# A change to a kernel

A Trainium2 kernel in raw Bass for eight cores. Each change is traced through the code before it is run; then its result is given, and at the end why.

## The inputs

From the reference program:

~~~python
D_MODEL = 2048
BATCH = 4
SEQ = 4096
DEPTH = 1
CONV_WIDTH = D_MODEL // 2
CONV_KERNEL = 31
ATTN_WIDTH = D_MODEL - CONV_WIDTH
N_HEADS = 16
HEAD_DIM = ATTN_WIDTH // N_HEADS
MIX_WIDTH = CONV_WIDTH + ATTN_WIDTH
DILATED_PATTERNS = ((128, 1), (512, 4), (2048, 16))
SPLITS = (CONV_WIDTH, CONV_WIDTH, CONV_WIDTH, ATTN_WIDTH, ATTN_WIDTH, ATTN_WIDTH, ATTN_WIDTH)
IN_WIDTH = sum(SPLITS)
SPLIT_POINTS = tuple(int(i) for i in np.cumsum(SPLITS)[:-1])
RMS_EPS = 1e-6
LN_EPS = 1e-5
MASK_VALUE = -1e30
def setup_inputs(seed: int = 0) -> dict:
    key = jax.random.key(seed)
    ks = jax.random.split(key, 13)
    f32 = jnp.float32
    nrm = lambda k, shape, scale: jax.random.normal(k, shape, f32) * scale
    return {
        "x": nrm(ks[0], (BATCH, SEQ, D_MODEL), 1.0),
        "norm_g": 1.0 + nrm(ks[1], (DEPTH, D_MODEL), 0.02),
        "w_in": nrm(ks[2], (DEPTH, D_MODEL, IN_WIDTH), D_MODEL ** -0.5),
        "conv_w": nrm(ks[3], (DEPTH, CONV_KERNEL, CONV_WIDTH), CONV_KERNEL ** -0.5),
        "conv_b": nrm(ks[4], (DEPTH, CONV_WIDTH), 0.01),
        "conv_norm_g": 1.0 + nrm(ks[5], (DEPTH, CONV_WIDTH), 0.02),
        "conv_norm_b": nrm(ks[6], (DEPTH, CONV_WIDTH), 0.01),
        "conv_pw_w": nrm(ks[7], (DEPTH, CONV_WIDTH, CONV_WIDTH), CONV_WIDTH ** -0.5),
        "conv_pw_b": nrm(ks[8], (DEPTH, CONV_WIDTH), 0.01),
        "q_norm_g": 1.0 + nrm(ks[9], (DEPTH, HEAD_DIM), 0.02),
        "k_norm_g": 1.0 + nrm(ks[10], (DEPTH, HEAD_DIM), 0.02),
        "w_out": nrm(ks[11], (DEPTH, MIX_WIDTH, D_MODEL), MIX_WIDTH ** -0.5),
    }
~~~

## The kernel

This version passes the check below. Parts that the changes do not touch are left out, as marked.

~~~python
import numpy as np
import ml_dtypes
from contextlib import ExitStack
import concourse.bass as bass
import concourse.mybir as mybir
from concourse.bass_utils import run_bass_kernel_spmd
F32 = mybir.dt.float32
BF16 = mybir.dt.bfloat16
ALU = mybir.AluOpType
AF = mybir.ActivationFunctionType
D = 2048
S = 4096
NB = 4
TPC = 2048
TB = 1024
IN_W = 7168
COL = dict(val=0, glu=1024, gate=2048, q=3072, k=4096, v=5120, bg=6144)
RMS_EPS = 1e-6
# ... lines 19 to 25 stand in the diff
def in_time(ap):
    return ap.rearrange("p (r j) -> p j r", r=16)
def by_time(ap):
    return ap.rearrange("p (j r) -> p r j", r=16)
def sl(start, count, step=1):
    return slice(start, start + (count - 1) * step + 1, step)
class Signal:
# ... lines 33 to 35 left out
    def tick(self, *key):
        self.n += self.step
        self.values[key] = self.n
        return self.sem, self.step
    def at(self, *key):
        return self.sem, self.known.get(key, 1)
    def now(self):
        return self.sem, self.n
# ... lines 44 to 46 left out
    def make(self, name, step=1):
        s = Signal(self.es.enter_context(self.nc.semaphore(name)), step, self.known.get(name, {}))
        self.all[name] = s
        return s
    def table(self):
        return {n: s.values for n, s in self.all.items()}
class Psum:
# ... lines 54 to 56 left out
        self.before, self.place, self.known = [None] * 8, {}, known
        self.uses = [0] * 12
    def take(self, key, unit):
        banks = (unit,) if unit < 8 else (2 * unit - 16, 2 * unit - 15)
        held = {self.before[b] for b in banks if self.before[b]}
        self.uses[unit] += 1
        self.place[key] = (unit, self.uses[unit])
        for b in banks:
            self.before[b] = self.place[key]
        return [(self.free_sem[u], n) for u, n in sorted(held)]
# ... lines 67 to 70 left out
    def freed(self, key):
        return self.free_sem[self.unit(key)], 1
    def full(self, key):
        unit, n = self.known.get(key, (8, 1))
        return self.full_sem[unit], n
    def done(self, key):
        unit, n = self.known.get(key, (8, 1))
        return self.free_sem[unit], n
# ... lines 79 to 81 left out
    def at(self, name, shape, dt, off):
        self.n += 1
        size = int(np.prod(shape[1:])) * (2 if dt == BF16 else 4)
        end = off + (size + 31) // 32 * 32
        assert end <= SB_END, (name, end)
        return self.nc.alloc_sbuf_tensor_at(f"{name}_{self.n}", list(shape), dt, offset=off), end
def build_once(known, known_units):
    nc = bass.Bass("TRN2", target_bir_lowering=False)
    dt_in = lambda name, shape, dt=F32: nc.dram_tensor(name, list(shape), dt, kind="ExternalInput").ap()
# ... lines 91 to 98 stand in the diff
    flag_d = dt_in("flag", [128, 1])
# ... lines 100 to 110 stand in the diff
    P = Psum(sg, known_units)
    mem = Mem(nc)
    pos = SB_BASE
    def keep(name, shape, dt):
        nonlocal pos
        t, pos = mem.at(name, shape, dt, pos)
        return t
    hTA = keep("hT", [128, 16, TB], BF16)
    wbuf, wpw = [], []
    for i in range(3):
        wpw.append(mem.at(f"wbufpw{i}", [128, 8, 1024], BF16, pos)[0])
        wbuf.append(keep(f"wbuf{i}", [128, 16, 512], BF16))
    hTB = mem.at("hTB", [128, 16, TB], BF16, pos)[0]
# ... lines 124 to 138 stand in the diff
    wkv = wbuf + [wkv3]
    masks = mem.at("masks", [128, 4, 1024], BF16, SB_END - 8192)[0]
    def region(specs, start):
        out, p = {}, start
        for name, count, shape, dt in specs:
            ts = []
            for i in range(count):
                t, p = mem.at(name + (str(i) if count > 1 else ""), shape, dt, p)
                ts.append(t)
            out[name] = ts if count > 1 else ts[0]
        return out, p
    NORM_SPEC = [("xt", 3, [128, D], F32), ("xn", 2, [128, D], BF16), ("gbt", 1, [128, D], F32), ("ss", 2, [128, 1], F32),
                 ("rs", 2, [128, 1], F32)]
    KV_SPEC = [("vnat", 1, [128, 8, 8, 2, 66], BF16), ("ksq", 2, [128, TB], BF16), ("kln", 2, [128, TB], F32),
               ("kTo", 2, [128, TB], BF16)]
# ... lines 154 to 167 stand in the diff
    atb2, pa = region([("vt", 2, [128, NVT, 132], BF16), ("pt", 6, [128, 1024], BF16), ("acc", 4, [128, TB], F32),
                       ("sgb", 2, [128, TB], BF16), ("kTw", 2, [128, 3 * TB], BF16)], pq)
    atb.update(atb2)
    otb, _ = region([("xr", 3, [128, 512], F32), ("ot", 2, [128, 512], F32)], SB_END - 8192 - 10240)
# ... lines 172 to 175 left out
    def bank(b):
        return PP[b // 2][:, (b % 2) * 512:(b % 2) * 512 + 512]
    def bank_bf(b):
        return PPb[b // 2][:, (b % 2) * 1024:(b % 2) * 1024 + 1024].rearrange("p (c t) -> p c t", c=8)
    def pair(key):
        return PP[P.unit(key) - 8]
    consts_in = sg.make("consts_in", 16)
    vec05_made = sg.make("vec05_made")
# ... lines 184 to 196 left out
    v_stored = sg.make("v_stored", 16)
# ... lines 198 to 210 stand in the diff
    var_made = sg.make("var_made")
    rstd_ln = sg.make("rstd_ln")
    rstd_made = sg.make("rstd_made")
    y_centred = sg.make("y_centred")
# ... lines 215 to 220 stand in the diff
    vt_in = [sg.make(f"vt_in{i}", 16) for i in range(2)]
# ... lines 222 to 234 left out
    ot_out = [sg.make(f"ot_out{i}", 16) for i in range(2)]
# ... lines 236 to 242 left out
    def weight(stage, blk, kind, i=0):
# ... lines 244 to 260 left out
    def norm_act(e):
        for it in range(34):
# ... lines 263 to 272 left out
            if it < 32:
# ... lines 274 to 280 left out
                e.activation(out=nb["rs"][i][:], in_=nb["ss"][i][:], func=AF.Ln, bias=RMS_EPS,
                             scale=1.0 / D).then_inc(*s0_ln.tick(it))
# ... lines 283 to 327 left out
        blk = ORDER[i]
# ... lines 329 to 346 left out
        def proj(hp, half):
            key = ("k", blk, hp)
            if half == 0:
                if i == 0 and hp % 4 == 0:
                    e.wait_ge(*kv_w_in[2 + hp // 4].at())
                for s in P.take(key, 8 + hp % 2):
                    e.wait_ge(*s)
            for c in range(16):
                m = e.matmul(pair(key)[:, half * 512:half * 512 + 512], lhsT=wkv[2 + hp // 4][:, c, (hp % 4) * 128:(hp % 4) * 128 + 128],
                             rhs=H[:, c, half * 512:half * 512 + 512], start=(c == 0), stop=(c == 15))
            if half == 1:
                m.then_inc(*P.filled(key))
        proj(0, 0)
        proj(0, 1)
        for hp in range(8):
# ... lines 362 to 374 left out
    def kv_act(e, i, bg):
        blk = ORDER[i]
# ... lines 377 to 390 left out
        for hp in range(8):
# ... lines 392 to 402 left out
            e.activation(out=kvb["kln"][j][:].rearrange("p (j r) -> p j r", r=16), in_=in_time(pair(kn)[:]), func=AF.Ln,
                         bias=RMS_EPS, scale=1.0 / 64).then_inc(*P.freed(kn))
            e.wait_ge(*P.done(kn))
            e.activation(out=kvb["kln"][j][:], in_=kvb["kln"][j][:], func=AF.Exp, scale=-0.5).then_inc(*kexp_made.tick(blk, hp))
    def kv_dve(e, i, bg):
        blk = ORDER[i]
        vnat = kvb["vnat"]
        ones_v = vnat[:].rearrange("p t g h e -> p (t g h) e")[:, :, 64:66]
        if i == 0:
            e.memset(ones_v, 1.0).then_inc(*ones_set.tick(0, 0))
            e.wait_ge(*ones_set.now())
            e.tensor_scalar(out=ones_v, in0=ones_v, scalar1=flag[:, 0:1], scalar2=None, op0=ALU.mult).then_inc(*ones_set.tick(0))
            for _ in range(3):
                next(bg)
        for tt in range(8):
# ... lines 418 to 423 left out
            e.wait_ge(*P.full(key))
            e.tensor_copy(out=vnat[:, tt, 4:8, :, 0:64],
                          in_=bank(P.unit(key)).rearrange("p (g h e) -> p g h e", h=2, e=64)).then_inc(*P.freed(key))
        for hp in range(8):
# ... lines 428 to 432 left out
            elif i:
                e.wait_ge(*k_stored[j].at(ORDER[i - 1], hp + 6))
            e.scalar_tensor_tensor(out=kvb["kTo"][j][:].rearrange("p (j r) -> p j r", r=16), in0=in_time(pair(key)[:]),
# ... lines 436 to 443 stand in the diff
            for _ in range(2):
                next(bg, None)
        for tt in range(8):
            norm_steps(bg, i, tt)
            if i == 2:
                for half in range(2):
                    e.wait_ge(*P.done(("tr", 23, half)))
                e.dma_start(out=h_s[:, 2 * tt:2 * tt + 2], in_=hTB[:, 2 * tt:2 * tt + 2]
                            ).then_inc(*(h_stored.tick() if tt == 7 else h_stored.tick(tt)))
        for cb in range(2):
            e.wait_ge(*P.done(("v", blk, cb, 7)))
            e.wait_ge(*P.done(("v", blk, cb, 6)))
            e.wait_ge(*P.done(("v", blk, cb, 5)))
# ... lines 457 to 460 left out
        for hp in range(8):
            norm_steps(bg, i, 8 + hp)
# ... lines 463 to 468 stand in the diff
                wb, w_ok, n = weight("conv", blk, kind, c // 4)
                e.wait_ge(*w_ok)
                key = (kind, blk, c)
                for s in P.take(key, u):
                    e.wait_ge(*s)
                for half in range(2):
                    for ck in range(16):
                        m = e.matmul(pair(key)[:, half * 512:half * 512 + 512], lhsT=wb[:, ck, (c % 4) * 128:(c % 4) * 128 + 128],
                                     rhs=hTA[:, ck, half * 512:half * 512 + 512], start=(ck == 0), stop=(ck == 15))
                m.then_inc(*P.filled(key))
                w_last[n] = key
        def halo(wi):
            for kind, name, b in (("hv", "val", 4), ("hg", "glu", 5)):
                wb, w_ok, n = weight("conv", blk, name, wi)
                e.wait_ge(*w_ok)
                key = (kind, wi)
                for s in P.take(key, b):
                    e.wait_ge(*s)
                for j in range(4):
                    for ck in range(16):
# ... lines 489 to 535 stand in the diff
                    m = e.matmul(pair(key)[:, half * 512:half * 512 + 512], lhsT=wb[:, ck, (c % 4) * 128:(c % 4) * 128 + 128],
# ... lines 537 to 553 stand in the diff
        if blk == 2:
            e.wait_ge(*v_stored.at(2))
            e.wait_ge(*k_stored[0].at(2, 6))
# ... lines 557 to 705 stand in the diff
            key = ("q", blk, hp)
            if half == 0:
                e.wait_ge(*w_ok)
                for s in P.take(key, 8 + hp % 2):
                    e.wait_ge(*s)
            for c in range(16):
                m = e.matmul(pair(key)[:, half * 512:half * 512 + 512], lhsT=wb[:, c, (hp % 4) * 128:(hp % 4) * 128 + 128],
                             rhs=hTA[:, c, half * 512:half * 512 + 512], start=(c == 0), stop=(c == 15))
# ... lines 714 to 723 stand in the diff
                e.wait_ge(*s)
            e.wait_ge(*qsq_made.at(blk, hp))
            for half in range(2):
# ... lines 727 to 733 stand in the diff
        for hp in range(8):
            key, qn, i = ("q", blk, hp), ("qn", blk, hp), hp % 2
            e.wait_ge(*P.full(key))
            if hp >= 2:
                e.wait_ge(*P.full(("qn", blk, hp - 2)))
            e.activation(out=qb["qsq"][i][:], in_=pair(key)[:], func=AF.Square).then_inc(*qsq_made.tick(blk, hp))
            e.wait_ge(*P.full(qn))
            if hp >= 2:
                e.wait_ge(*P.done(("q", blk, hp - 2)))
            e.activation(out=qb["qln"][i][:], in_=pair(qn)[:], func=AF.Ln, bias=RMS_EPS, scale=1.0 / 64).then_inc(*P.freed(qn))
# ... lines 744 to 750 stand in the diff
            e.scalar_tensor_tensor(out=mixT[:, 8 + hp, :], in0=pair(key)[:], scalar=qkg[:, 0:1], in1=qb["qln"][hp % 2][:],
                                   op0=ALU.mult, op1=ALU.mult).then_inc(*P.freed(key))
# ... lines 753 to 907 left out
    def attn_sp(e, blk):
        e0 = blk * TB
        lo = e0 - 2 * TB
        def load_k(hp):
            e.dma_start(out=atb["kTw"][hp % 2][:], in_=kT_s[hp, :, lo:e0 + TB]).then_inc(*k_in[hp % 2].tick(blk, hp))
        def load_v(hp, part):
# ... lines 914 to 917 left out
            else:
# ... lines 919 to 924 left out
                e.dma_start(out=vt[:, 37:45],
                            in_=v_s[e0:e0 + TB, hp, :].rearrange("(p r) e -> p r e", r=8)).then_inc(*sig.tick(blk, hp))
        e.wait_ge(*swish_made.at(blk, 7))
# ... lines 928 to 932 left out
                e.wait_ge(*k_stored[1].at(b, 7))
# ... lines 934 to 941 stand in the diff
            i = hp % 2
            for h in range(2):
                e.wait_ge(*P.done(("o", blk, hp, h, 1)))
# ... lines 945 to 956 left out
            e.wait_ge(*den_out.now())
# ... lines 958 to 963 left out
        def tile(n, chunks):
            cb, tt = n // 8, n % 8
            wb, w_ok, wn = weight("out", blk, "out", cb)
            if tt == 0 and chunks[0] == 0:
                e.wait_ge(*w_ok)
            key, b = ("out", blk, n), n % 6
            if chunks[0] == 0:
                for s in P.take(key, b):
                    e.wait_ge(*s)
            for c in chunks:
                m = e.matmul(bank(b), lhsT=mixT[:, c, tt * 128:(tt + 1) * 128], rhs=wb[:, c, :], start=(c == 0), stop=(c == 15))
            if chunks[-1] == 15:
                m.then_inc(*P.filled(key))
                w_last[wn] = key
# ... lines 978 to 1018 left out
    with es, nc.Block() as block:
        @block.tensor
        def _(e):
            e.wait_ge(*vec05_made.at())
# ... lines 1023 to 1031 left out
        def _(e):
# ... lines 1033 to 1035 left out
            e.wait_ge(*vec05_made.at())
            for blk in (2, 3):
                conv_act(e, blk)
                q_act(e, blk)
                attn_act(e, blk)
# ... lines 1041 to 1053 stand in the diff
                attn_dve(e, blk)
                out_dve(e, blk)
        @block.gpsimd
        def _(e):
            for n, kind in enumerate(("v", "v", "k", "k")):
                if n >= 2:
                    e.wait_ge(*x_in[0].at(3 * n - 3))
# ... lines 1061 to 1066 stand in the diff
                elif n == 2:
                    e.wait_ge(*P.full(("k", 2, 3)))
                else:
                    e.wait_ge(*P.full(w_last[n - 3]))
                if kind == "pw":
                    dst, src = wpw[n % 3], pw_d
                elif kind == "out":
                    dst, src = wbuf[n % 3], w_out[:, i * 512:i * 512 + 512]
                else:
                    dst, src = wbuf[n % 3], w_in[:, COL[kind] + i * 512:COL[kind] + i * 512 + 512]
                e.dma_start(out=dst[:], in_=src.rearrange("(c p) n -> p c n", p=128)).then_inc(*w_in_slot[n % 3].tick(n))
        @block.sync
# ... lines 1079 to 1090 stand in the diff
            e.wait_ge(*ot_out[1].now())
    return nc, sg.table(), P.place
# ... lines 1093 to 1095 left out
def _masks():
# ... lines 1097 to 1111 left out
    for c in range(2):
        places = np.array([4 * (u // 2) + 2 * c + u % 2 for u in range(8)])
        r8, j8 = np.repeat(places, 8)[None, :], np.tile(np.arange(8), 8)[None, :]
        r16, j16 = np.repeat(places, 16)[None, :], np.tile(np.arange(16), 8)[None, :]
        m[:, 2 + c, 0:64] = band(16 * j8 + r8 + 128 - a)
        m[:, 2 + c, 64:128] = band(16 * j8 + r8 - a)
# ... lines 1118 to 1140 stand in the diff
        **_consts(),
    )
    in_maps = []
    for c in range(8):
        b, half = c // 2, c % 2
        main = x[b, half * TPC:(half + 1) * TPC]
        halo = x[b, 0:TPC] if half == 1 else np.zeros((TPC, D), np.float32)
# ... lines 1148 to 1155 left out
        b, half = c // 2, c % 2
        out[b, half * TPC:(half + 1) * TPC] = res.results[c]["out"]
    return out
~~~

## The check

Each version is built for the chip and then run in the instruction-level simulator with its race detector on. The run must end, and the outputs must be finite and agree with the reference within bounds. A version can fail by a data race, a semaphore race, a deadlock, NaN or inf, wrong values, a read of memory that it has not written, or a refusal by the build. The simulator fills memory that was never written with NaN and refuses most reads of bytes that still belong to an earlier tile.

## Change 1, to the kernel above

~~~diff
--- before.py
+++ after.py
@@ -19,7 +19,6 @@
 LN_EPS = 1e-5
 SB_BASE = 16512
 SB_END = 229344
-NPE = 19
 NVT = 45
 def by_place(ap):
     return ap.rearrange("p (r j) -> p r j", r=16)
@@ -91,8 +90,9 @@
     xe = dt_in("xe", [2 * TPC, D])
     gb = dt_in("gb", [128, D])
     w_in = dt_in("w_in", [D, IN_W])
-    convw_d = dt_in("convw", [128, 8, 31])
-    vec_d = dt_in("vec", [128, 4, 8])
+    taps_d = dt_in("taps", [128, 8, 144])
+    vecq_d = dt_in("vecq", [128, 3, 32])
+    pwb_d = dt_in("pwb", [128, 8])
     qkg_d = dt_in("qkg", [128, 2])
     pw_d = dt_in("pw", [1024, 1024])
     w_out = dt_in("w_out", [D, D])
@@ -100,11 +100,14 @@
     masks_d = dt_in("masks", [128, 4, 1024], BF16)
     ident_d = dt_in("ident", [128, 128], BF16)
     onesbd_d = dt_in("onesbd", [128, 128], BF16)
-    onesf_d = dt_in("onesf", [128, 128], BF16)
+    onesq_d = dt_in("onesq", [128, 128], BF16)
+    identq_d = dt_in("identq", [128, 32], BF16)
     out_d = nc.dram_tensor("out", [TPC, D], F32, kind="ExternalOutput").ap()
     kT_s = nc.dram_tensor("kT_s", [8, 128, 2 * TPC], BF16, kind="Internal").ap()
     v_s = nc.dram_tensor("v_s", [2 * TPC, 8, 132], BF16, kind="Internal").ap()
     h_s = nc.dram_tensor("h_s", [128, 16, TB], BF16, kind="Internal").ap()
+    u_s = nc.dram_tensor("u_s", [2, 4, 32, 4, 264], BF16, kind="Internal").ap()
+    sw_s = nc.dram_tensor("sw_s", [2, 4, 32, 4, 256], BF16, kind="Internal").ap()
     d_s = nc.dram_tensor("d_s", [4, 1, TB], F32, kind="Internal").ap()
     es = ExitStack()
     sg = Signals(nc, es, known)
@@ -124,15 +127,16 @@
     mixT = keep("mixT", [128, 16, TB], BF16)
     ident = keep("ident", [128, 128], BF16)
     onesbd = keep("onesbd", [128, 128], BF16)
-    onesf = keep("onesf", [128, 128], BF16)
-    convw = keep("convw", [128, 8, 31], F32)
-    vec = keep("vec", [128, 4, 8], F32)
-    vec05 = keep("vec05", [128, 2, 8], F32)
-    vec025 = keep("vec025", [128, 2, 8], F32)
+    onesq = keep("onesq", [128, 128], BF16)
+    identq = keep("identq", [128, 32], BF16)
+    taps = keep("taps", [128, 8, 144], BF16)
+    vecq = keep("vecq", [128, 3, 32], F32)
+    vec05 = keep("vec05", [128, 2, 32], F32)
+    vec025 = keep("vec025", [128, 2, 32], F32)
     pwb05 = keep("pwb05", [128, 8], F32)
     qkg = keep("qkg", [128, 2], F32)
     flag = keep("flag", [128, 1], F32)
-    u_tail = keep("u_tail", [128, 8, 32], F32)
+    u_tail = keep("u_tail", [128, 8, 4, 8], BF16)
     arena = pos
     wkv3 = mem.at("wkv3", [128, 16, 512], BF16, SB_END - 16384)[0]
     htail = mem.at("htail", [128, 16, 32], BF16, SB_END - 16384 - 1024)[0]
@@ -154,14 +158,13 @@
     kvb, p0 = region(KV_SPEC, arena)
     nb, p1 = region(NORM_SPEC, p0)
     assert p1 <= SB_END - 16384 - 1024
-    cvy, py = region([("y", 1, [128, 8, TB], F32)], arena)
+    cvy, py = region([("y", 1, [128, 32, 256], F32)], arena)
     y = cvy["y"]
-    cvb, pc = region([("u", 2, [128, TB + 32], F32), ("ubf", 2, [128, TB + 32], BF16), ("th", 2, [128, TB], F32),
-                      ("hv", 2, [128, TB], F32), ("accA", 1, [128, TB], F32), ("wd", 2, [128, NPE, 128], BF16),
-                      ("hsg", 1, [128, 128], F32)], py)
-    lnb, pl = region([("ybf", 2, [128, TB], BF16), ("ysq", 2, [128, TB], BF16), ("mean", 1, [128, TB], F32),
-                      ("rstd", 1, [128, TB], F32), ("th2", 2, [128, TB], F32), ("vp", 2, [128, TB], F32),
-                      ("sga", 1, [128, 8, TB], BF16), ("gth", 1, [128, TB], F32)], py)
+    cvb, pc = region([("ybf", 2, [128, 4, 256], BF16), ("ysq", 2, [128, 4, 256], BF16), ("th", 1, [128, TB], F32),
+                      ("ubf", 2, [128, 4, 264], BF16), ("us", 2, [128, 4, 264], BF16), ("wt", 2, [128, 144, 32], BF16)], py)
+    lnb, pl = region([("th2", 2, [128, 4, 256], F32), ("vp", 2, [128, 4, 256], F32), ("gth", 1, [128, TB], F32),
+                      ("mean", 1, [128, 256], F32), ("tmp", 1, [128, 256], F32), ("rstd", 1, [128, 256], F32),
+                      ("swb", 2, [128, 4, 256], BF16), ("swT", 1, [128, 8, TB], BF16)], py)
     qb, pq = region([("qsq", 2, [128, TB], BF16), ("qln", 2, [128, TB], F32)], arena)
     atb, _ = region([("bth", 1, [128, TB], F32), ("inv", 1, [128, TB], F32), ("den", 2, [128, 2, 8], F32),
                      ("rden", 2, [128, 2, 8], F32)], arena)
@@ -198,13 +201,12 @@
     h_stored = sg.make("h_stored", 16)
     h_in = sg.make("h_in", 16)
     htail_made = sg.make("htail_made")
-    hsg_made = sg.make("hsg_made")
-    tail_made = sg.make("tail_made")
     u_made = sg.make("u_made")
-    ubf_made = sg.make("ubf_made")
-    wd_made = sg.make("wd_made")
-    tap_y = sg.make("tap_y")
-    tap_a = sg.make("tap_a")
+    u_stored = sg.make("u_stored", 16)
+    u_in = [sg.make(f"u_in{i}", 16) for i in range(2)]
+    wt_made = sg.make("wt_made")
+    taps_in = sg.make("taps_in", 16)
+    taps_made = sg.make("taps_made")
     ybf_made = sg.make("ybf_made")
     ysq_made = sg.make("ysq_made")
     stat_added = sg.make("stat_added")
@@ -215,6 +217,8 @@
     y_scaled = sg.make("y_scaled")
     th2_made = sg.make("th2_made")
     vp_made = sg.make("vp_made")
+    sw_stored = sg.make("sw_stored", 16)
+    sw_in = sg.make("sw_in", 16)
     swish_made = sg.make("swish_made")
     gth_made = sg.make("gth_made")
     k_in = [sg.make(f"k_in{i}", 16) for i in range(2)]
@@ -436,8 +440,10 @@
                                    scalar=qkg[:, 1:2], in1=kvb["kln"][j][:].rearrange("p (j r) -> p j r", r=16),
                                    op0=ALU.mult, op1=ALU.mult).then_inc(*P.freed(key))
         if i == 1:
-            e.tensor_copy(out=htail[:].rearrange("p c (r j) -> p c r j", j=2),
-                          in_=hTA[:].rearrange("p c (r j) -> p c r j", j=64)[:, :, :, 62:64]).then_inc(*htail_made.tick())
+            for q in range(4):
+                m = e.tensor_copy(out=htail[:, :, 8 * q:8 * q + 8].rearrange("p c (j s) -> p c j s", s=4),
+                                  in_=hTA[:].rearrange("p c (s q j) -> p q c j s", q=4, j=64)[:, q, :, 62:64])
+            m.then_inc(*htail_made.tick())
     def kv_sp(e, i, bg):
         blk = ORDER[i]
         if i == 0:
@@ -463,6 +469,10 @@
             e.wait_ge(*P.done(("k", blk, hp)))
             e.dma_start(out=kT_s[hp, :, blk * TB:(blk + 1) * TB],
                         in_=kvb["kTo"][hp % 2][:]).then_inc(*k_stored[hp % 2].tick(blk, hp))
+    def of_phase(ap, q):
+        return ap.rearrange("p (s q j) -> p q j s", q=4, j=64)[:, q]
+    def by_steps(ap):
+        return ap.rearrange("p (j s) -> p s j", s=4)
     def conv_pe(e, blk):
         def proj(c):
             for kind, u in (("val", 8), ("glu", 9)):
@@ -489,47 +499,36 @@
                         m = e.matmul(bank(b)[:, 32 * j:32 * j + 32], lhsT=wb[:, ck, j * 128:(j + 1) * 128],
                                      rhs=htail[:, ck, :], start=(ck == 0), stop=(ck == 15))
                 m.then_inc(*P.filled(key))
-        if blk == 2:
-            e.wait_ge(*htail_made.at())
-            halo(0)
-        else:
-            e.wait_ge(*h_in.at())
-        proj(0)
-        for c in range(8):
-            if blk == 2 and c == 3:
-                halo(1)
-            if c + 1 < 8:
-                proj(c + 1)
+        def conv(c):
             key = ("cv", blk, c)
-            for s in P.take(key, 10 + c % 2):
+            for s in P.take(key, 10):
                 e.wait_ge(*s)
-            e.wait_ge(*ubf_made.at(blk, c))
-            e.wait_ge(*wd_made.at(blk, c))
-            for half in range(2):
-                for n_ in range(NPE):
-                    k = 31 - NPE + n_
-                    m = e.matmul(pair(key)[:, half * 512:half * 512 + 512], lhsT=cvb["wd"][c % 2][:, n_, :],
-                                 rhs=cvb["ubf"][c % 2][:, 2 + k + half * 512:2 + k + half * 512 + 512],
-                                 start=(n_ == 0), stop=(n_ == NPE - 1))
+            e.wait_ge(*u_in[c % 2].at(blk, c))
+            e.wait_ge(*wt_made.at(blk, c))
+            wt = cvb["wt"][c % 2][:].rearrange("k (x p) c -> k x (p c)", p=4)
+            for g in range(4):
+                for d in range(9):
+                    m = e.matmul(pair(key)[:, 256 * g:256 * g + 256], lhsT=wt[:, 9 * g + d, :],
+                                 rhs=cvb["us"][c % 2][:, g, 8 - d:264 - d], start=(d == 0), stop=(d == 8))
             m.then_inc(*P.filled(key))
-        for u, kind in ((8, "S"), (9, "Q")):
-            for s in P.take((kind, blk), u):
-                e.wait_ge(*s)
-        for c in range(8):
-            for kind, tile, ok in (("S", "ybf", ybf_made), ("Q", "ysq", ysq_made)):
+        def stats(c):
+            for kind, tile, ok, b in (("S", "ybf", ybf_made, 6), ("Q", "ysq", ysq_made, 7)):
+                if c == 0:
+                    for s in P.take((kind, blk), b):
+                        e.wait_ge(*s)
                 e.wait_ge(*ok.at(blk, c))
-                for half in range(2):
-                    m = e.matmul(pair((kind, blk))[:, half * 512:half * 512 + 512], lhsT=onesf[:],
-                                 rhs=lnb[tile][c % 2][:, half * 512:half * 512 + 512], start=(c == 0), stop=(c == 7))
+                for g in range(4):
+                    m = e.matmul(bank(b)[:, 0:256], lhsT=onesq[:], rhs=cvb[tile][c % 2][:, g, :],
+                                 start=(c == 0 and g == 0), stop=(c == 7 and g == 3))
                 if c == 7:
                     m.then_inc(*P.filled((kind, blk)))
             if c < 7:
                 m.then_inc(*stat_added.tick(blk, c))
-        for c in range(8):
+        def gate(c):
             wb, w_ok, n = weight("conv", blk, "gate", c // 4)
             e.wait_ge(*w_ok)
             key = ("gate", blk, c)
-            for s in P.take(key, 8 + (c + 2) % 4):
+            for s in P.take(key, 8 + c % 2 if c < 4 else 8 + c % 3):
                 e.wait_ge(*s)
             for half in range(2):
                 for ck in range(16):
@@ -537,17 +536,38 @@
                                  rhs=hTA[:, ck, half * 512:half * 512 + 512], start=(ck == 0), stop=(ck == 15))
             m.then_inc(*P.filled(key))
             w_last[n] = key
+        if blk == 2:
+            e.wait_ge(*htail_made.at())
+            halo(0)
+        else:
+            e.wait_ge(*h_in.at())
+        for c in range(8):
+            if blk == 2 and c == 4:
+                halo(1)
+            proj(c)
+            if c:
+                conv(c - 1)
+            if c >= 2:
+                stats(c - 2)
+        gate(0)
+        conv(7)
+        stats(6)
+        gate(1)
+        stats(7)
+        for c in range(2, 8):
+            gate(c)
+    def pw_pe(e, blk):
         wb, w_ok, n = weight("conv", blk, "pw")
         e.wait_ge(*w_ok)
-        e.wait_ge(*swish_made.at(blk, 7))
+        e.wait_ge(*sw_in.at(blk, 7))
         for co in range(8):
             key = ("pw", blk, co)
-            for s in P.take(key, 8 + (co + 2) % 4):
+            for s in P.take(key, 10 + co % 2):
                 e.wait_ge(*s)
             for half in range(2):
                 for ci in range(8):
                     m = e.matmul(pair(key)[:, half * 512:half * 512 + 512], lhsT=wb[:, ci, co * 128:(co + 1) * 128],
-                                 rhs=mixT[:, 8 + ci, half * 512:half * 512 + 512], start=(ci == 0), stop=(ci == 7))
+                                 rhs=lnb["swT"][:, ci, half * 512:half * 512 + 512], start=(ci == 0), stop=(ci == 7))
             m.then_inc(*P.filled(key))
             w_last[n] = key
     def conv_act(e, blk):
@@ -557,149 +577,180 @@
             e.wait_ge(*k_stored[1].at(2, 7))
         else:
             e.wait_ge(*mixb_made.at(2, 7, 1))
+        def squares(c):
+            e.wait_ge(*P.done(("cv", blk, c)))
+            if c >= 2:
+                e.wait_ge(*stat_added.at(blk, c - 2))
+            e.copy(out=cvb["ybf"][c % 2][:], in_=y[:, 4 * c:4 * c + 4, :]).then_inc(*ybf_made.tick(blk, c))
+            e.activation(out=cvb["ysq"][c % 2][:], in_=y[:, 4 * c:4 * c + 4, :], func=AF.Square).then_inc(*ysq_made.tick(blk, c))
         for c in range(8):
-            i = c % 2
+            if c:
+                e.wait_ge(*u_made.at(blk, c - 1))
             if blk == 2 and c % 4 == 0:
                 wi = c // 4
-                if wi:
-                    e.wait_ge(*P.done(("hv", wi - 1)))
                 e.wait_ge(*P.full(("hg", wi)))
-                e.activation(out=cvb["hsg"][:], in_=bank(5)[:, 0:128], func=AF.Tanh, scale=0.5).then_inc(*P.freed(("hg", wi)))
+                e.activation(out=cvb["th"][:, 0:128], in_=bank(5)[:, 0:128], func=AF.Tanh, scale=0.5).then_inc(*P.freed(("hg", wi)))
+                e.wait_ge(*P.done(("hv", wi)))
             e.wait_ge(*P.full(("glu", blk, c)))
-            if c >= 2:
-                e.wait_ge(*u_made.at(blk, c - 2))
-            e.activation(out=cvb["th"][i][:].rearrange("p (j r) -> p j r", r=16), in_=in_time(pair(("glu", blk, c))[:]),
-                         func=AF.Tanh, scale=0.5).then_inc(*P.freed(("glu", blk, c)))
-            e.activation(out=cvb["hv"][i][:].rearrange("p (j r) -> p j r", r=16), in_=in_time(pair(("val", blk, c))[:]),
-                         func=AF.Copy, scale=0.5).then_inc(*P.freed(("val", blk, c)))
-            if c >= 2:
-                e.wait_ge(*P.full(("cv", blk, c - 2)))
-            for n_ in range(NPE):
-                k = 31 - NPE + n_
-                m = e.activation(out=cvb["wd"][i][:, n_, :], in_=ident[:], func=AF.Copy, scale=convw[:, c, k:k + 1])
-            m.then_inc(*wd_made.tick(blk, c))
-            e.wait_ge(*u_made.at(blk, c))
-            e.copy(out=cvb["ubf"][i][:], in_=cvb["u"][i][:]).then_inc(*ubf_made.tick(blk, c))
-        e.wait_ge(*P.done(("cv", blk, 7)))
-        for c in range(8):
-            i = c % 2
-            if c >= 2:
-                e.wait_ge(*stat_added.at(blk, c - 2))
-            e.copy(out=lnb["ybf"][i][:], in_=y[:, c, :]).then_inc(*ybf_made.tick(blk, c))
-            e.activation(out=lnb["ysq"][i][:], in_=y[:, c, :], func=AF.Square).then_inc(*ysq_made.tick(blk, c))
-        e.wait_ge(*P.done(("Q", blk)))
-        e.activation(out=lnb["rstd"][:], in_=lnb["vp"][0][:], func=AF.Ln, bias=LN_EPS).then_inc(*rstd_ln.tick(blk))
-        e.wait_ge(*rstd_ln.now())
-        e.activation(out=lnb["rstd"][:], in_=lnb["rstd"][:], func=AF.Exp, scale=-0.5).then_inc(*rstd_made.tick(blk))
+            e.activation(out=cvb["th"][:], in_=pair(("glu", blk, c))[:], func=AF.Tanh,
+                         scale=0.5).then_inc(*P.freed(("glu", blk, c)))
+            if c:
+                squares(c - 1)
+        squares(7)
         if blk == 3:
             e.wait_ge(*ot_out[0].at(2, 30))
             e.wait_ge(*ot_out[1].at(2, 31))
-        for c in range(8):
-            i = c % 2
+        def gate(c):
             e.wait_ge(*P.full(("gate", blk, c)))
             if c:
                 e.wait_ge(*P.done(("gate", blk, c - 1)))
             e.activation(out=lnb["gth"][:], in_=pair(("gate", blk, c))[:], func=AF.Tanh, scale=0.5).then_inc(*gth_made.tick(blk, c))
+        e.wait_ge(*P.full(("S", blk)))
+        e.wait_ge(*P.full(("Q", blk)))
+        gate(0)
+        e.wait_ge(*P.done(("Q", blk)))
+        e.activation(out=lnb["rstd"][:], in_=lnb["tmp"][:], func=AF.Ln, bias=LN_EPS).then_inc(*rstd_ln.tick(blk))
+        e.wait_ge(*rstd_ln.now())
+        e.activation(out=lnb["rstd"][:], in_=lnb["rstd"][:], func=AF.Exp, scale=-0.5).then_inc(*rstd_made.tick(blk))
+        for c in range(8):
+            i = c % 2
             if c >= 2:
                 e.wait_ge(*swish_made.at(blk, c - 2))
             e.wait_ge(*y_scaled.at(blk, c))
-            e.activation(out=lnb["th2"][i][:], in_=y[:, c, :], func=AF.Tanh, scale=vec05[:, 0, c:c + 1],
-                         bias=vec05[:, 1, c:c + 1]).then_inc(*th2_made.tick(blk, c))
+            for g in range(4):
+                n = 4 * c + g
+                m = e.activation(out=lnb["th2"][i][:, g, :], in_=y[:, n, :], func=AF.Tanh, scale=vec05[:, 0, n:n + 1],
+                                 bias=vec05[:, 1, n:n + 1])
+            m.then_inc(*th2_made.tick(blk, c))
+            for g in range(4):
+                n = 4 * c + g
+                m = e.activation(out=lnb["vp"][i][:, g, :], in_=y[:, n, :], func=AF.Identity, scale=vec025[:, 0, n:n + 1],
+                                 bias=vec025[:, 1, n:n + 1])
+            m.then_inc(*vp_made.tick(blk, c))
+            if c + 1 < 8:
+                gate(c + 1)
     def conv_dve(e, blk):
         if blk == 2:
             e.wait_ge(*v_stored.at(2))
             e.wait_ge(*k_stored[0].at(2, 6))
             e.wait_ge(*k_stored[1].at(2, 7))
-        def merge(c):
+        def tap_weights(c):
+            if c >= 2:
+                e.wait_ge(*P.full(("cv", blk, c - 2)))
+            e.tensor_tensor(out=cvb["wt"][c % 2][:], in0=identq[:].unsqueeze(1).to_broadcast([128, 144, 32]),
+                            in1=taps[:, c, :].unsqueeze(2).to_broadcast([128, 144, 32]), op=ALU.mult).then_inc(*wt_made.tick(blk, c))
+        def taken(c):
             e.wait_ge(*P.full(("cv", blk, c)))
-            e.tensor_tensor(out=y[:, c, :], in0=pair(("cv", blk, c))[:], in1=y[:, c, :],
+            e.tensor_tensor(out=y[:, 4 * c:4 * c + 4, :], in0=pair(("cv", blk, c))[:].rearrange("p (g j) -> p g j", g=4),
+                            in1=vecq[:, 0, 4 * c:4 * c + 4].unsqueeze(2).to_broadcast([128, 4, 256]),
                             op=ALU.add).then_inc(*P.freed(("cv", blk, c)))
+        if blk == 2:
+            e.wait_ge(*taps_made.at())
+        tap_weights(0)
+        tap_weights(1)
         for c in range(8):
-            i = c % 2
-            u, yc, aa = cvb["u"][i], y[:, c, :], cvb["accA"]
+            ub = cvb["ubf"][c % 2]
             if blk == 2 and c % 4 == 0:
                 wi = c // 4
                 e.wait_ge(*P.done(("hg", wi)))
-                e.tensor_scalar(out=cvb["hsg"][:], in0=cvb["hsg"][:], scalar1=1.0, scalar2=0.5, op0=ALU.add,
-                                op1=ALU.mult).then_inc(*hsg_made.tick(wi))
-                e.wait_ge(*hsg_made.now())
                 e.wait_ge(*P.full(("hv", wi)))
-                for j in range(4):
-                    m = e.tensor_tensor(out=by_time(u_tail[:, c + j, :]), in0=by_place(bank(4)[:, 32 * j:32 * j + 32]),
-                                        in1=by_place(cvb["hsg"][:, 32 * j:32 * j + 32]), op=ALU.mult)
-                m.then_inc(*P.freed(("hv", wi)))
+                e.scalar_tensor_tensor(out=u_tail[:, c:c + 4].rearrange("p c q i -> p (c q i)"), in0=cvb["th"][:, 0:128],
+                                       scalar=1.0, in1=bank(4)[:, 0:128], op0=ALU.add, op1=ALU.mult).then_inc(*P.freed(("hv", wi)))
             if c >= 2:
-                e.wait_ge(*ubf_made.at(blk, c - 2))
+                e.wait_ge(*u_stored.at(blk, c - 2))
+            elif blk == 3:
+                e.wait_ge(*u_stored.at(2, c + 6))
             if blk == 2:
                 e.wait_ge(*P.done(("hv", c // 4)))
             else:
-                e.wait_ge(*tail_made.at(blk - 1, c))
-            e.tensor_copy(out=u[:, 0:32], in_=u_tail[:, c, :])
+                e.wait_ge(*u_made.at(2, c))
+            e.tensor_copy(out=ub[:, :, 0:8], in_=u_tail[:, c])
+            e.wait_ge(*P.done(("glu", blk, c)))
+            for q in range(4):
+                m = e.scalar_tensor_tensor(out=ub[:, q, 8:264].rearrange("p (j s) -> p j s", s=4), in0=of_phase(cvb["th"][:], q),
+                                           scalar=1.0, in1=of_phase(pair(("val", blk, c))[:], q), op0=ALU.add, op1=ALU.mult)
+                if q == 2:
+                    m.then_inc(*u_made.tick(blk, c, 0))
+            m.then_inc(*P.freed(("val", blk, c)))
             e.wait_ge(*P.done(("val", blk, c)))
-            e.scalar_tensor_tensor(out=u[:, 32:32 + TB], in0=cvb["th"][i][:], scalar=1.0, in1=cvb["hv"][i][:], op0=ALU.add, op1=ALU.mult).then_inc(*u_made.tick(blk, c))
-            e.wait_ge(*u_made.now())
-            e.tensor_copy(out=u_tail[:, c, :], in_=u[:, TB:TB + 32]).then_inc(*tail_made.tick(blk, c))
-            e.tensor_scalar(out=yc, in0=u[:, 2:2 + TB], scalar1=convw[:, c, 0:1], scalar2=vec[:, 0, c:c + 1],
-                            op0=ALU.mult, op1=ALU.add).then_inc(*tap_y.tick(blk, c, 0))
+            e.tensor_copy(out=u_tail[:, c], in_=ub[:, :, 256:264]).then_inc(*u_made.tick(blk, c))
             if c:
-                e.wait_ge(*tap_y.at(blk, c - 1, "sum"))
-            e.tensor_scalar(out=aa[:], in0=u[:, 3:3 + TB], scalar1=convw[:, c, 1:2], scalar2=None,
-                            op0=ALU.mult).then_inc(*tap_a.tick(blk, c, 1))
-            for k in range(2, 31 - NPE):
-                if k % 2 == 0:
-                    e.wait_ge(*tap_y.now())
-                    e.scalar_tensor_tensor(out=yc, in0=u[:, 2 + k:2 + k + TB], scalar=convw[:, c, k:k + 1], in1=yc,
-                                           op0=ALU.mult, op1=ALU.add).then_inc(*tap_y.tick(blk, c, k))
-                else:
-                    e.wait_ge(*tap_a.now())
-                    e.scalar_tensor_tensor(out=aa[:], in0=u[:, 2 + k:2 + k + TB], scalar=convw[:, c, k:k + 1], in1=aa[:],
-                                           op0=ALU.mult, op1=ALU.add).then_inc(*tap_a.tick(blk, c, k))
-            e.wait_ge(*tap_y.now())
-            e.wait_ge(*tap_a.now())
-            e.tensor_tensor(out=yc, in0=yc, in1=aa[:], op=ALU.add).then_inc(*tap_y.tick(blk, c, "sum"))
-            if c >= 1:
-                merge(c - 1)
-        e.wait_ge(*tap_y.now())
-        merge(7)
-        mean, rstd, tmp = lnb["mean"], lnb["rstd"], lnb["vp"][0]
+                taken(c - 1)
+            if 1 <= c < 7:
+                tap_weights(c + 1)
+        taken(7)
+        mean, rstd, tmp = lnb["mean"], lnb["rstd"], lnb["tmp"]
+        if blk == 3:
+            e.wait_ge(*ot_out[0].at(2, 30))
+            e.wait_ge(*ot_out[1].at(2, 31))
+        e.wait_ge(*P.full(("S", blk)))
         e.wait_ge(*P.full(("Q", blk)))
-        e.tensor_scalar(out=mean[:], in0=pair(("S", blk))[:], scalar1=1.0 / 1024, scalar2=None,
+        e.tensor_scalar(out=mean[:], in0=bank(6)[:, 0:256], scalar1=1.0 / 1024, scalar2=None,
                         op0=ALU.mult).then_inc(*P.freed(("S", blk)))
         e.wait_ge(*P.done(("S", blk)))
         e.tensor_tensor(out=tmp[:], in0=mean[:], in1=mean[:], op=ALU.mult).then_inc(*var_made.tick(blk))
         e.wait_ge(*var_made.now())
-        e.scalar_tensor_tensor(out=tmp[:], in0=pair(("Q", blk))[:], scalar=1.0 / 1024, in1=tmp[:], op0=ALU.mult,
+        e.scalar_tensor_tensor(out=tmp[:], in0=bank(7)[:, 0:256], scalar=1.0 / 1024, in1=tmp[:], op0=ALU.mult,
                                op1=ALU.subtract).then_inc(*P.freed(("Q", blk)))
         if blk == 2:
             e.wait_ge(*h_stored.at())
-        else:
-            e.wait_ge(*ot_out[0].at(2, 30))
-            e.wait_ge(*ot_out[1].at(2, 31))
+        def each(ap):
+            return ap[:].unsqueeze(1).to_broadcast([128, 4, 256])
         for c in range(8):
             i = c % 2
-            yc, th2, vp = y[:, c, :], lnb["th2"][i], lnb["vp"][i]
-            e.tensor_tensor(out=yc, in0=yc, in1=mean[:], op=ALU.subtract).then_inc(*y_centred.tick(blk, c))
+            yc, th2, vp = y[:, 4 * c:4 * c + 4, :], lnb["th2"][i], lnb["vp"][i]
+            e.tensor_tensor(out=yc, in0=yc, in1=each(mean), op=ALU.subtract).then_inc(*y_centred.tick(blk, c))
             e.wait_ge(*y_centred.now())
             if c == 0:
                 e.wait_ge(*rstd_made.at(blk))
-            e.tensor_tensor(out=yc, in0=yc, in1=rstd[:], op=ALU.mult).then_inc(*y_scaled.tick(blk, c))
-            e.wait_ge(*y_scaled.now())
-            e.tensor_scalar(out=vp[:], in0=yc, scalar1=vec025[:, 0, c:c + 1], scalar2=vec025[:, 1, c:c + 1],
-                            op0=ALU.mult, op1=ALU.add).then_inc(*vp_made.tick(blk, c))
-            e.wait_ge(*vp_made.now())
+            e.tensor_tensor(out=yc, in0=yc, in1=each(rstd), op=ALU.mult).then_inc(*y_scaled.tick(blk, c))
+            e.wait_ge(*gth_made.at(blk, c))
+            e.scalar_tensor_tensor(out=mixT[:, c, :], in0=lnb["gth"][:], scalar=1.0, in1=pair(("gate", blk, c))[:],
+                                   op0=ALU.add, op1=ALU.mult).then_inc(*P.freed(("gate", blk, c)))
+            e.wait_ge(*vp_made.at(blk, c))
             e.wait_ge(*th2_made.at(blk, c))
-            e.scalar_tensor_tensor(out=mixT[:, 8 + c, :], in0=th2[:], scalar=1.0, in1=vp[:], op0=ALU.add,
+            if c >= 2:
+                e.wait_ge(*sw_stored.at(blk, c - 2))
+            e.scalar_tensor_tensor(out=lnb["swb"][i][:], in0=th2[:], scalar=1.0, in1=vp[:], op0=ALU.add,
                                    op1=ALU.mult).then_inc(*swish_made.tick(blk, c))
-            e.wait_ge(*gth_made.at(blk, c))
-            e.scalar_tensor_tensor(out=lnb["sga"][:, c, :], in0=lnb["gth"][:], scalar=1.0, in1=pair(("gate", blk, c))[:],
-                                   op0=ALU.add, op1=ALU.mult).then_inc(*P.freed(("gate", blk, c)))
-        for c in range(4, 8):
+    def pw_dve(e, blk):
+        for c in range(8):
             e.wait_ge(*P.done(("gate", blk, c)))
         for co in range(8):
             key = ("pw", blk, co)
             e.wait_ge(*P.full(key))
-            e.scalar_tensor_tensor(out=by_place(mixT[:, co, :]), in0=by_time(pair(key)[:]), scalar=pwb05[:, co:co + 1],
-                                   in1=by_place(lnb["sga"][:, co, :]), op0=ALU.add, op1=ALU.mult).then_inc(*P.freed(key))
+            for q in range(4):
+                out = mixT[:, co, :].rearrange("p (s q j) -> p q s j", q=4, j=64)[:, q]
+                m = e.scalar_tensor_tensor(out=out, in0=by_steps(pair(key)[:, 256 * q:256 * q + 256]), scalar=pwb05[:, co:co + 1],
+                                           in1=out, op0=ALU.add, op1=ALU.mult)
+            m.then_inc(*P.freed(key))
+    def conv_sp(e, blk):
+        for c in range(8):
+            us = cvb["us"][c % 2]
+            e.wait_ge(*u_made.at(blk, c))
+            if c >= 2:
+                e.wait_ge(*u_in[c % 2].at(blk, c - 2))
+            elif blk == 3:
+                e.wait_ge(*u_in[c % 2].at(2, c + 6))
+            e.dma_start(out=u_s[c % 2].rearrange("g c q j -> (g c) q j"), in_=cvb["ubf"][c % 2][:]).then_inc(*u_stored.tick(blk, c))
+            e.wait_ge(*u_stored.now())
+            if c >= 2:
+                e.wait_ge(*P.full(("cv", blk, c - 2)))
+            for q in range(4):
+                e.dma_start(out=us[32 * q:32 * q + 32], in_=u_s[c % 2, :, :, q, :].rearrange("g c j -> c g j")
+                            ).then_inc(*(u_in[c % 2].tick(blk, c) if q == 3 else u_in[c % 2].tick(blk, c, q)))
+        for c in range(8):
+            e.wait_ge(*swish_made.at(blk, c))
+            if c >= 2:
+                e.wait_ge(*sw_in.at(blk, c - 2))
+            elif blk == 3:
+                e.wait_ge(*sw_in.at(2, c + 6))
+            e.dma_start(out=sw_s[c % 2].rearrange("q c g j -> (q c) g j"), in_=lnb["swb"][c % 2][:]).then_inc(*sw_stored.tick(blk, c))
+            e.wait_ge(*sw_stored.now())
+            for g in range(4):
+                e.dma_start(out=lnb["swT"][32 * g:32 * g + 32, c, :].rearrange("p (q j) -> p q j", q=4),
+                            in_=sw_s[c % 2, :, :, g, :].rearrange("q c j -> c q j")
+                            ).then_inc(*(sw_in.tick(blk, c) if g == 3 else sw_in.tick(blk, c, g)))
     def q_pe(e, blk):
         def proj(hp, half):
             wb, w_ok, n = weight("attn", blk, "q", hp // 4)
@@ -714,10 +765,12 @@
             if half == 1:
                 m.then_inc(*P.filled(key))
                 w_last[n] = key
-        proj(0, 0)
-        proj(0, 1)
+        for hp in range(2):
+            proj(hp, 0)
+            proj(hp, 1)
+        pw_pe(e, blk)
         for hp in range(8):
-            if hp + 1 < 8:
+            if 1 <= hp < 7:
                 proj(hp + 1, 0)
             key = ("qn", blk, hp)
             for s in P.take(key, 10):
@@ -727,7 +780,7 @@
                 m = e.matmul(pair(key)[:, half * 512:half * 512 + 512], lhsT=onesbd[:],
                              rhs=qb["qsq"][hp % 2][:, half * 512:half * 512 + 512], start=True, stop=True)
             m.then_inc(*P.filled(key))
-            if hp + 1 < 8:
+            if 1 <= hp < 7:
                 proj(hp + 1, 1)
     def q_act(e, blk):
         e.wait_ge(*swish_made.at(blk, 7))
@@ -744,7 +797,7 @@
             e.wait_ge(*P.done(qn))
             e.activation(out=qb["qln"][i][:], in_=qb["qln"][i][:], func=AF.Exp, scale=-0.5).then_inc(*qexp_made.tick(blk, hp))
     def q_dve(e, blk):
-        e.wait_ge(*P.full(("pw", blk, 7)))
+        pw_dve(e, blk)
         for hp in range(8):
             key = ("q", blk, hp)
             e.wait_ge(*qexp_made.at(blk, hp))
@@ -934,8 +987,7 @@
         for hp in range(2):
             load_v(hp, 0)
             load_v(hp, 1)
-        e.wait_ge(*P.done(("pw", blk, 6)))
-        e.wait_ge(*P.done(("pw", blk, 7)))
+        e.wait_ge(*P.full(("pw", blk, 7)))
         load_k(0)
         load_k(1)
         for hp in range(8):
@@ -1041,13 +1093,16 @@
         @block.vector
         def _(e):
             e.wait_ge(*consts_in.at())
-            e.tensor_scalar(out=pwb05[:], in0=vec[:, 3, :], scalar1=0.5, scalar2=None, op0=ALU.mult).then_inc(*vec05_made.tick(0))
-            e.tensor_scalar(out=vec025[:], in0=vec[:, 1:3, :], scalar1=0.25, scalar2=None, op0=ALU.mult).then_inc(*vec05_made.tick(1))
-            e.tensor_scalar(out=vec05[:], in0=vec[:, 1:3, :], scalar1=0.5, scalar2=None, op0=ALU.mult).then_inc(*vec05_made.tick())
+            e.tensor_scalar(out=pwb05[:], in0=pwb05[:], scalar1=0.5, scalar2=None, op0=ALU.mult).then_inc(*vec05_made.tick(0))
+            e.tensor_scalar(out=vec025[:], in0=vecq[:, 1:3, :], scalar1=0.25, scalar2=None, op0=ALU.mult).then_inc(*vec05_made.tick(1))
+            e.tensor_scalar(out=vec05[:], in0=vecq[:, 1:3, :], scalar1=0.5, scalar2=None, op0=ALU.mult).then_inc(*vec05_made.tick())
             e.wait_ge(*vec05_made.now())
             norm = norm_dve(e)
             for i in range(4):
                 kv_dve(e, i, norm)
+                if i == 0:
+                    e.wait_ge(*taps_in.at())
+                    e.tensor_scalar(out=taps[:], in0=taps[:], scalar1=0.5, scalar2=None, op0=ALU.mult).then_inc(*taps_made.tick())
             for blk in (2, 3):
                 conv_dve(e, blk)
                 q_dve(e, blk)
@@ -1061,6 +1116,7 @@
                 first = COL[kind] + n % 2 * 512
                 e.dma_start(out=wkv[n][:], in_=w_in[:, first:first + 512].rearrange("(c p) n -> p c n", p=128)
                             ).then_inc(*kv_w_in[n].tick())
+            e.dma_start(out=taps[:], in_=taps_d).then_inc(*taps_in.tick())
             for n, (stage, blk, kind, i) in enumerate(loads):
                 if n < 2:
                     e.wait_ge(*P.full(("v", 2, n, 7)))
@@ -1079,12 +1135,13 @@
         def _(e):
             norm = norm_sp(e)
             next(norm)
-            for n, (dst, src) in enumerate(((ident, ident_d), (onesbd, onesbd_d), (onesf, onesf_d), (convw, convw_d),
-                                            (vec, vec_d), (qkg, qkg_d), (flag, flag_d))):
-                e.dma_start(out=dst[:], in_=src).then_inc(*(consts_in.tick() if n == 6 else consts_in.tick(n)))
+            for n, (dst, src) in enumerate(((ident, ident_d), (onesbd, onesbd_d), (onesq, onesq_d), (identq, identq_d),
+                                            (vecq, vecq_d), (pwb05, pwb_d), (qkg, qkg_d), (flag, flag_d))):
+                e.dma_start(out=dst[:], in_=src).then_inc(*(consts_in.tick() if n == 7 else consts_in.tick(n)))
             for i in range(4):
                 kv_sp(e, i, norm)
             for blk in (2, 3):
+                conv_sp(e, blk)
                 attn_sp(e, blk)
                 out_sp(e, blk)
             e.wait_ge(*ot_out[0].now())
@@ -1118,23 +1175,36 @@
         for t in range(7):
             m[:, 2 + c, 128 + 128 * t:256 + 128 * t] = band(16 * j16 + r16 - a)
     return m
+def _taps(w):
+    a = np.zeros((4, 32, 8, 4, 9, 4), np.float32)
+    wg = w.reshape(31, 8, 4, 32)
+    for q in range(4):
+        for d in range(9):
+            for p in range(4):
+                k = 30 - (4 * d + p - q)
+                if 0 <= k <= 30:
+                    a[q, :, :, :, d, p] = wg[k].transpose(2, 0, 1)
+    return np.ascontiguousarray(a.reshape(128, 8, 144))
 def _consts():
     bf = ml_dtypes.bfloat16
     onesbd = np.zeros((128, 128), np.float32)
     onesbd[:64, :64] = 1
     onesbd[64:, 64:] = 1
     return dict(masks=_masks().astype(bf), ident=np.eye(128, dtype=np.float32).astype(bf),
-                onesbd=onesbd.astype(bf), onesf=np.ones((128, 128), np.float32).astype(bf))
+                onesbd=onesbd.astype(bf), onesq=np.kron(np.eye(4, dtype=np.float32), np.ones((32, 32), np.float32)).astype(bf),
+                identq=np.tile(np.eye(32, dtype=np.float32), (4, 1)).astype(bf))
 def kernel(x, norm_g, w_in, conv_w, conv_b, conv_norm_g, conv_norm_b, conv_pw_w, conv_pw_b,
            q_norm_g, k_norm_g, w_out):
     f = lambda a: np.ascontiguousarray(np.asarray(a, dtype=np.float32))
     x = f(x)
+    cq = lambda v: np.tile(f(v)[0].reshape(32, 32).T, (4, 1))
     cm = lambda v: np.ascontiguousarray(f(v)[0].reshape(8, 128).T)
     shared = dict(
         gb=np.ascontiguousarray(np.broadcast_to(f(norm_g)[0], (128, D))),
         w_in=f(w_in)[0],
-        convw=np.ascontiguousarray(f(conv_w)[0].reshape(31, 8, 128).transpose(2, 1, 0)),
-        vec=np.ascontiguousarray(np.stack([cm(conv_b), cm(conv_norm_g), cm(conv_norm_b), cm(conv_pw_b)], axis=1)),
+        taps=_taps(f(conv_w)[0]),
+        vecq=np.ascontiguousarray(np.stack([cq(conv_b), cq(conv_norm_g), cq(conv_norm_b)], axis=1)),
+        pwb=cm(conv_pw_b),
         qkg=np.ascontiguousarray(np.stack([np.tile(f(q_norm_g)[0], 2), np.tile(f(k_norm_g)[0], 2)], axis=1)),
         pw=f(conv_pw_w)[0],
         w_out=f(w_out)[0],
~~~

### Trace

1. Hunks in order.
 - `NPE` goes. Inputs become `taps`, `vecq`, `pwb`, `onesq`, `identq`; DRAM scratch `u_s`, `sw_s` is added.
 - Kept SBUF changes; `u_tail` becomes bf16 `[128,8,4,8]`.
 - `cvb`/`lnb` regions are rebuilt; `y` becomes `[128,32,256]`.
 - Semaphores: `u_stored`, `u_in[2]`, `wt_made`, `taps_in`, `taps_made`, `sw_stored`, `sw_in` added; tap semaphores removed.
 - `htail` is reordered by phase.
 - `conv_pe`: conv in pair 10, stats in banks 6 and 7, gates in pairs 8 to 10. `pw_pe` moves into `q_pe`, in pairs 10 and 11.
 - `conv_act`, `conv_dve`, `pw_dve` are rewritten; `conv_sp` is new.
 - `attn_sp` waits on pw full; the constant loads and host packing change.

2. Space. 131200 + 3·256 + 64 + 2304 + 384 + 256 + 256 + 32 + 32 + 32 + 512 = 135840 = `arena`. KV is 33280 bytes and NORM 41088, so `p1` = 210208. The asserted limit is 229344 − 16384 − 1024 = 211936, so it fits by 1728. `lnb` ends at arena + 32768 + 44032 = 212640; attention ends at arena + 81152 = 216992, below `masks` at 221152.

3. Constants. The list has eight entries, ident to flag, and the last tick is at `n == 7`, so every load is counted before `consts_in.at()` passes. `pwb05` is loaded then scaled in place. The fp32-to-bf16 `taps` load is on gpsimd, where the Trainium skill allows a casting DMA. DVE waits `taps_in` before scaling and `taps_made` before `tap_weights(0)`.

4. Convolution indices. Place order is r·64+j with r = 4s+q, so `of_phase` yields time 4(4j+s)+q. `htail` takes j = 62, 63: eight positions per phase, stored at 8q. `u_tail[:, c:c+4]` flattened matches bank 4's 32-column blocks. Matmul d reads `8 - d:264 - d`, 256 columns, lag 4d+p−q; `_taps` uses k = 30 − lag. `wt` viewed as 36 × (p c) gives 128 output columns. The indices agree. The factor 0.5 dropped from `val` returns in `taps`.

5. Does another group's start flag destroy a convolution sum? Two g values share a bank, but each finishes d = 0..8 before the next starts; the Trainium skill says a first matmul clears bits, not data. S and Q interleave in different banks, 6 and 7. Those sums survive.

6. PSUM reuse and deadlock. `halo(0)` holds banks 4 and 5; `conv(0)` takes pair 10, the same banks, and waits on `hv`/`hg`, which DVE and ACT release at c=0. `halo(1)` at c=4 waits for cv 2, released by `taken(2)` in DVE trip 3. At the end `gate(0)`, `gate(1)` take pairs 8 and 9; `stats(7)` is issued before `gate(2)` must wait for gate 0. DVE frees gate c before waiting for `vp_made` c, and ACT's `gate(c+1)` follows those outputs. No cycle appears. After `pw_pe`, `qn` 0 takes pair 10 from pw 6, freed by `pw_dve`, which precedes `q_dve` work.

7. Conv buffers. ACT overwrites the single `th` only after `u_made.at(blk, c - 1)`, ticked behind DVE's reads. `ubf` waits `u_stored` c−2; `us` waits cv c−2 full; `u_s[c%2]` waits `u_in[c%2]` c−2; `wt` waits cv c−2 full. `ybf`/`ysq` wait `stat_added` c−2. Each reused slot has its wait.

8. Does `lnb` overwrite live `cvb` bytes? `gth` lies over `us`, `mean` over `us`/`wt`, `th2` over `ybf`/`ysq`. ACT and DVE wait `P.full` of S and Q first, so PE has read all of them, and conv 7 implies `u_in` 7 and hence `u_stored` 7. `swT` overlaps `htail` and, for block 3, `xr`; it is filled after `swish_made`, behind `ot_out` 30 and 31. `kTw` over `swT` is held by pw 7 full. `mixT` over `hTB` is held by `h_stored`.

9. Semaphores of the first half of `conv_sp`. `u_stored` is waited with `now()` after each single store, so two stores never share it in flight. `u_in` is split by parity: for c=2 on `u_in[0]`, SP first waits trip 0's value 64, and the new reads follow cv 0 full, which implies PE's wait passed. No count can be filled by a neighbour.

10. The second half uses one `sw_in`. At c=0 four reads raise it by 64 in all; at c=1, after `swish_made` 1 and the store wait, four more reads raise it to 128. Is there a wait for trip 0's reads before trip 1's are issued? `if c >= 2: e.wait_ge(*sw_in.at(blk, c - 2))` does not run at c=1, and `sw_stored.now()` covers only the store. So eight reads can be in flight on one semaphore when c=2 waits for 64.

11. Could queue order save that? All eight reads are issued from SP. The Trainium skill says completion is not FIFO per issuing engine, and that two in-flight DMAs sharing a semaphore let a threshold be met by the later one's increments. With block 2 starting at 0, part of trip 0's 64 plus part of trip 1's can make 64. The store of trip 2 into `sw_s[0]` may then overwrite bytes that trip 0's reads still need. A middle trip repeats it: c=5 waits 256 while the reads of trip 4 run toward 320. In block 3, c=0 waits for (2,6) at 448, but by then PE has passed 512 for (2,7), so that one is settled.

12. Is another order hidden behind DVE? `swish_made(c)` waits `sw_stored` c−2, which says nothing of the reads back into `swT`. PE waits on `sw_in` only at `at(blk, 7)`, a full total. The printed lines close nothing for c = 2 to 7.

13. Remaining places. `sw_s` packing (q c) g j, `swT` columns q·256+m, and `by_steps` into (s q j) agree, so values are right if order holds. Stat totals divide by 1024 over 8 × 4 groups of 32 channels. DVE operations each have at most one PSUM tensor input.

14. Weighing. Space, indices, banks and liveness hold on the printed lines. The one fault is `sw_in` at c=2 in block 2: its threshold can be met by different increments. The possible overwrite of `sw_s` is a consequence of that same wait. The forecast is a semaphore race.

Verdict before the run: it fails with a semaphore race (chance of passing: 9 in 100).

### Result

The version passed the check. It also gave the right result on a Trainium2 chip.

## Why change 1 passed

A near version deadlocked:

~~~text
DeadlockException: Deadlock detected!
simulate(): machine quiescent with 5 timeline(s) still parked — deadlock:
  Core 0: DVE is stuck at I-15121 (EventSemaphore, just before kernel.py:668): tail_made (Sem151) is 0 and must be >= 1. Nothing found on this core adds to it.
  Core 0: ACT is stuck at I-13501 (EventSemaphore, just before kernel.py:596): u_made (Sem152) is 16 and must be >= 18. DVE I-15126 (TensorScalarPtr, kernel.py:671) would add 1, but comes 5 instructions after I-15121, where DVE is stuck; 15 more instructions would add to it.
[cut]
~~~

From that version to this one:

~~~diff
--- before.py
+++ after.py
@@ -202,5 +202,4 @@
     h_in = sg.make("h_in", 16)
     htail_made = sg.make("htail_made")
-    tail_made = sg.make("tail_made")
     u_made = sg.make("u_made")
     u_stored = sg.make("u_stored", 16)
@@ -665,5 +664,5 @@
                 e.wait_ge(*P.done(("hv", c // 4)))
             else:
-                e.wait_ge(*tail_made.at(2, c))
+                e.wait_ge(*u_made.at(2, c))
             e.tensor_copy(out=ub[:, :, 0:8], in_=u_tail[:, c])
             e.wait_ge(*P.done(("glu", blk, c)))
~~~

The near version stopped at the carry of `u_tail` from block 2 into block 3. The change deletes the ticks of `tail_made` and gives its duty to `u_made`. The near version kept `e.wait_ge(*tail_made.at(2, c))`. With no tick, `self.known.get(key, 1)` yields 1, and the message shows that: `tail_made` is 0, must be >= 1, and nothing adds to it. DVE parked at block 3, c=0. Block 2 had given `u_made` two ticks for each c, so 16, and ACT waited for 18, the value of (3, 0).

Here the wait is `e.wait_ge(*u_made.at(2, c))`. The copy into `u_tail[:, c]` ticks that key, so the value, 2c+2, is reached and orders the read after the write. Earlier, the tick of `tail_made` on the same copy did this. The code decides this case.

The shared `sw_in` holds by a rule of the Trainium skill: a semaphore increment is a strongly ordered write that lands after every earlier write of its SDMA engine. The store of trip 1 spans 128 partitions, hence 16 engines, and is issued from SP behind the reads of trip 0. `e.wait_ge(*sw_stored.now())` therefore returns after all 64 counts of those reads. How the simulator orders this is not shown.

The trace in hindsight. Steps 10 to 12 went wrong, and 14 rests on them. Step 10 said "`sw_stored.now()` covers only the store". That was assumed. Both sides of the store have 128 as slowest dimension, so it uses all 16 engines, and each increment lands after that engine's part of the earlier reads, their increments included. So the reads of trips 0 and 1 are never in flight together, and when SP waits for 64 at c=2 the count came from trip 0 alone; likewise 256 at c=5.

Step 11 cited the page's two warnings without testing their conditions: a later transfer on one engine, and two transfers really in flight. Step 12 then found that "the printed lines close nothing", though the store wait does.

No step visited the removed `tail_made` wait or asked which tick `u_made.at(2, c)` meets. The printed `then_inc(*u_made.tick(blk, c))` answers it.

To carry over. When a change drops a semaphore, check that each remaining wait names a key that some instruction still ticks. When reads from one queue share a semaphore, check whether a wait on a later DMA that uses all 16 engines already implies their completion.
